# Gate and up projections of the FFN: seven-product block multiplication on two of the eight K chunks, with 512-wide units

A Trainium2 kernel in Tile, reviewed for correctness before it was run.

## The reference

~~~python
import jax, jax.numpy as jnp
from jax import lax
import numpy as np
D_MODEL = 2048
BATCH = 1
SEQ = 256
DEPTH = 2
N_MIXERS = 2
N_ATTN_LAYERS = (DEPTH + N_MIXERS - 1) // N_MIXERS
N_RNN_LAYERS = DEPTH // N_MIXERS
GRID_W = 64
ROPE_THETA = 10000.0
HEAD_DIM = 128
N_Q_HEADS = D_MODEL // HEAD_DIM
N_KV_HEADS = 4
GQA_GROUP = N_Q_HEADS // N_KV_HEADS
Q_BLOCK = 128
ROPE_AXIS_DIM = HEAD_DIM // 2
ROPE_FREQS = ROPE_AXIS_DIM // 2
QKV_DIM = (N_Q_HEADS + 2 * N_KV_HEADS) * HEAD_DIM
D_RNN = D_MODEL
RNN_BLOCK_W = 256
RNN_BLOCKS = D_RNN // RNN_BLOCK_W
CONV_W = 4
CONV_LEFT = 2
CONV_RIGHT = CONV_W - 1 - CONV_LEFT
LRU_C = 8.0
D_FF = -(-8 * D_MODEL // (3 * 256)) * 256
EPS = 1e-6
kernel_name = "hybrid_axial_gqa_rglru_encoder"
def rms_norm(x, g):
    xf = x.astype(jnp.float32)
    y = xf * lax.rsqrt(jnp.mean(xf * xf, axis=-1, keepdims=True) + EPS)
    return (y * g.astype(jnp.float32)).astype(x.dtype)
def axial_rope_tables(seq_len):
    rows_n = seq_len // GRID_W
    freqs = ROPE_THETA ** (-jnp.arange(ROPE_FREQS, dtype=jnp.float32) / ROPE_FREQS)
    row_ang = jnp.arange(rows_n, dtype=jnp.float32)[:, None, None] * freqs
    col_ang = jnp.arange(GRID_W, dtype=jnp.float32)[None, :, None] * freqs
    shape = (rows_n, GRID_W, ROPE_FREQS)
    ang = jnp.stack([jnp.broadcast_to(row_ang, shape), jnp.broadcast_to(col_ang, shape)], axis=-2)
    ang = ang.reshape(seq_len, 2, ROPE_FREQS)
    return jnp.cos(ang), jnp.sin(ang)
def apply_axial_rope(x, cos, sin):
    xr = x.astype(jnp.float32).reshape(*x.shape[:-1], 2, 2, ROPE_FREQS)
    x1, x2 = xr[..., 0, :], xr[..., 1, :]
    c = cos[None, :, None]
    s = sin[None, :, None]
    out = jnp.stack([x1 * c - x2 * s, x2 * c + x1 * s], axis=-2)
    return out.reshape(x.shape).astype(x.dtype)
def attention_mixer(h, w_qkv, q_gain, k_gain, w_o, cos, sin):
    b, s, _ = h.shape
    qkv = h @ w_qkv
    q, k, v = jnp.split(qkv, [N_Q_HEADS * HEAD_DIM, (N_Q_HEADS + N_KV_HEADS) * HEAD_DIM], axis=-1)
    q = q.reshape(b, s, N_Q_HEADS, HEAD_DIM)
    k = k.reshape(b, s, N_KV_HEADS, HEAD_DIM)
    v = v.reshape(b, s, N_KV_HEADS, HEAD_DIM)
    q = apply_axial_rope(rms_norm(q, q_gain), cos, sin) * (HEAD_DIM ** -0.5)
    k = apply_axial_rope(rms_norm(k, k_gain), cos, sin)
    n_blocks = s // Q_BLOCK
    qb = q.reshape(b, n_blocks, Q_BLOCK, N_KV_HEADS, GQA_GROUP, HEAD_DIM).transpose(1, 0, 2, 3, 4, 5)
    def one_block(q_blk):
        sc = jnp.einsum('bqkgd,bskd->bkgqs', q_blk, k).astype(jnp.float32)
        p = jax.nn.softmax(sc, axis=-1).astype(v.dtype)
        return jnp.einsum('bkgqs,bskd->bqkgd', p, v)
    o = lax.map(one_block, qb)
    o = o.transpose(1, 0, 2, 3, 4, 5).reshape(b, s, N_Q_HEADS * HEAD_DIM)
    return o @ w_o
def depthwise_conv_centred(x, w, bias):
    y = lax.conv_general_dilated(
        x, w[:, None, :], window_strides=(1,), padding=[(CONV_LEFT, CONV_RIGHT)],
        dimension_numbers=('NWC', 'WIO', 'NWC'), feature_group_count=x.shape[-1])
    return y + bias
def block_diag_linear(x, w, bias):
    b, s, _ = x.shape
    xb = x.reshape(b, s, RNN_BLOCKS, RNN_BLOCK_W)
    return jnp.einsum('bsni,nij->bsnj', xb, w).reshape(b, s, D_RNN) + bias
def rg_lru(x, w_a, b_a, w_i, b_i, lam, reverse):
    xf = x.astype(jnp.float32)
    r = jax.nn.sigmoid(block_diag_linear(xf, w_a, b_a).astype(jnp.float32))
    i = jax.nn.sigmoid(block_diag_linear(xf, w_i, b_i).astype(jnp.float32))
    log_a = -LRU_C * r * jax.nn.softplus(-lam.astype(jnp.float32))
    a = jnp.exp(log_a)
    u = jnp.sqrt(-jnp.expm1(2.0 * log_a)) * (i * xf)
    def combine(e1, e2):
        a1, b1 = e1
        a2, b2 = e2
        return a1 * a2, a2 * b1 + b2
    _, hs = lax.associative_scan(combine, (a, u), axis=1, reverse=reverse)
    return hs
def recurrent_mixer(h, w_in, conv_w, conv_b, w_a, b_a, w_i, b_i, lam, w_out):
    xy = h @ w_in
    xb, yb = jnp.split(xy, 2, axis=-1)
    yb = jax.nn.gelu(yb, approximate=True)
    xb = depthwise_conv_centred(xb, conv_w, conv_b)
    h_fwd = rg_lru(xb, w_a[0], b_a[0], w_i[0], b_i[0], lam[0], reverse=False)
    h_bwd = rg_lru(xb, w_a[1], b_a[1], w_i[1], b_i[1], lam[1], reverse=True)
    out = (h_fwd + h_bwd).astype(h.dtype) * yb
    return out @ w_out
def swiglu(h, w_gate, w_up, w_down):
    return (jax.nn.silu(h @ w_gate) * (h @ w_up)) @ w_down
def setup_inputs(seed: int = 0) -> dict:
    key = jax.random.key(seed)
    ks = jax.random.split(key, 24)
    f32 = jnp.float32
    def nrm(k, shape, fan_in):
        return jax.random.normal(k, shape, f32) * (fan_in ** -0.5)
    def small(k, shape, scale=0.01):
        return jax.random.normal(k, shape, f32) * scale
    u = jax.random.uniform(ks[15], (N_RNN_LAYERS, 2, D_RNN), f32, minval=0.9, maxval=0.999)
    s_lam = u ** (1.0 / LRU_C)
    rnn_lambda = jnp.log(s_lam) - jnp.log1p(-s_lam)
    return {
        "x": jax.random.normal(ks[0], (BATCH, SEQ, D_MODEL), f32),
        "norm_mix": 1.0 + small(ks[1], (DEPTH, D_MODEL), 0.02),
        "norm_ffn": 1.0 + small(ks[2], (DEPTH, D_MODEL), 0.02),
        "attn_w_qkv": nrm(ks[3], (N_ATTN_LAYERS, D_MODEL, QKV_DIM), D_MODEL),
        "attn_q_gain": 1.0 + small(ks[4], (N_ATTN_LAYERS, HEAD_DIM), 0.02),
        "attn_k_gain": 1.0 + small(ks[5], (N_ATTN_LAYERS, HEAD_DIM), 0.02),
        "attn_w_o": nrm(ks[6], (N_ATTN_LAYERS, N_Q_HEADS * HEAD_DIM, D_MODEL), N_Q_HEADS * HEAD_DIM),
        "rnn_w_in": nrm(ks[7], (N_RNN_LAYERS, D_MODEL, 2 * D_RNN), D_MODEL),
        "rnn_conv_w": nrm(ks[8], (N_RNN_LAYERS, CONV_W, D_RNN), CONV_W),
        "rnn_conv_b": small(ks[9], (N_RNN_LAYERS, D_RNN)),
        "rnn_w_a": nrm(ks[10], (N_RNN_LAYERS, 2, RNN_BLOCKS, RNN_BLOCK_W, RNN_BLOCK_W), RNN_BLOCK_W),
        "rnn_b_a": small(ks[11], (N_RNN_LAYERS, 2, D_RNN)),
        "rnn_w_i": nrm(ks[12], (N_RNN_LAYERS, 2, RNN_BLOCKS, RNN_BLOCK_W, RNN_BLOCK_W), RNN_BLOCK_W),
        "rnn_b_i": small(ks[13], (N_RNN_LAYERS, 2, D_RNN)),
        "rnn_lambda": rnn_lambda,
        "rnn_w_out": nrm(ks[14], (N_RNN_LAYERS, D_RNN, D_MODEL), D_RNN),
        "ffn_w_gate": nrm(ks[16], (DEPTH, D_MODEL, D_FF), D_MODEL),
        "ffn_w_up": nrm(ks[17], (DEPTH, D_MODEL, D_FF), D_MODEL),
        "ffn_w_down": nrm(ks[18], (DEPTH, D_FF, D_MODEL), D_FF),
    }
def reference(x, norm_mix, norm_ffn, attn_w_qkv, attn_q_gain, attn_k_gain, attn_w_o,
              rnn_w_in, rnn_conv_w, rnn_conv_b, rnn_w_a, rnn_b_a, rnn_w_i, rnn_b_i,
              rnn_lambda, rnn_w_out, ffn_w_gate, ffn_w_up, ffn_w_down):
    seq_len = x.shape[1]
    cos, sin = axial_rope_tables(seq_len)
    for i in range(DEPTH):
        j = i // N_MIXERS
        h = rms_norm(x, norm_mix[i])
        if i % N_MIXERS == 0:
            mix = attention_mixer(h, attn_w_qkv[j], attn_q_gain[j], attn_k_gain[j], attn_w_o[j], cos, sin)
        else:
            mix = recurrent_mixer(h, rnn_w_in[j], rnn_conv_w[j], rnn_conv_b[j], rnn_w_a[j], rnn_b_a[j],
                                  rnn_w_i[j], rnn_b_i[j], rnn_lambda[j], rnn_w_out[j])
        x = x + mix
        x = x + swiglu(rms_norm(x, norm_ffn[i]), ffn_w_gate[i], ffn_w_up[i], ffn_w_down[i])
    return x
_drawn_inputs = setup_inputs
def setup_inputs(seed=0):
    import zlib
    import numpy as np
    out = dict(_drawn_inputs(seed))
    spreads = {}
    factors = {'norm_mix': 3.765,
     'norm_ffn': 2.669,
     'attn_q_gain': 8.0,
     'attn_k_gain': 8.0,
     'rnn_b_a': 44.938,
     'rnn_b_i': 32.626,
     'rnn_conv_b': 3.228}
    for name, (base, spread) in spreads.items():
        noise = np.random.default_rng([zlib.crc32(name.encode()), seed]).standard_normal(out[name].shape)
        drawn = base * np.exp(spread * noise) if base else spread * noise
        out[name] = __import__('jax').numpy.asarray(drawn.astype(out[name].dtype))
    for name, factor in factors.items():
        out[name] = (out[name] * factor).astype(out[name].dtype)
    return out
~~~

## The kernel before

This version passed the check below.

~~~python
from contextlib import ExitStack
from functools import partial
import numpy as np
import concourse.bacc as bacc
import concourse.bass as bass
import concourse.tile as tile
from concourse import mybir
from concourse._compat import with_exitstack
from concourse.bass_utils import run_bass_kernel_spmd
F32 = mybir.dt.float32
F32R = mybir.dt.float32r
AF = mybir.ActivationFunctionType
ALU = mybir.AluOpType
AX = mybir.AxisListType
P = 128
S = 256
D = 2048
KT = D // P
NQ = 16
NKV = 4
GROUP = NQ // NKV
NBLK = 8
DFF = 5632
PARTS = [16, 14, 14]
HALF = 8
CHUNK = HALF * P
WIDE = 512
NW = D // WIDE
COMMON = {"nsq", "ssq", "nm", "nr", "rsq_s"}
EPS = 1e-6
LRU_C = 8.0
GRID_W = 64
WARM = 11
FIRST = 26
ONES = 12
NORM = 9
TURN = 8
SPREAD = 22
ROTATE = (6, 10, 14, 18)
KEYS = (42, 45, 48, 51)
VALUE = 30
USUAL = (17, 22, 17, 8, 9)
LATE = ((10, 23, 15, 13, 9), (5, 15, 17, 9, 5))
GATE_BUFS = 4
WHEN = (18, 25, 32, 39, 42, 46, 50, 54, 58, 60, 62, 64, 66, 70, 74)
WHEN_LAST = (5, 9, 13, 17, 19, 20, 21, 24, 24, 25, 26, 27, 33, 39, 39)
PK = {}
_o = 0
for _n, _w in (
    ("norm_mix", 32), ("gains", 2), ("norm_ffn", 32), ("conv_w", 64), ("conv_b", 16),
    ("b_a", 32), ("b_i", 32), ("lam", 32),
):
    PK[_n] = _o
    _o += _w
PKW = _o
PK0 = 34
AXES = [64 * a + 32 * h + f for h in range(2) for a in range(2) for f in range(32)]
@with_exitstack
def trunk(ctx, tc, w, out):
    nc = tc.nc
    act, dve, pool, pe, sync = nc.scalar, nc.vector, nc.gpsimd, nc.tensor, nc.sync
    cst = ctx.enter_context(tc.tile_pool(name="cst", bufs=1))
    wp = ctx.enter_context(tc.tile_pool(name="wp", bufs=3))
    xp = ctx.enter_context(tc.tile_pool(name="xp", bufs=16))
    tp = ctx.enter_context(tc.tile_pool(name="tp", bufs=2))
    scope = [tp]
    ps_a = ctx.enter_context(tc.tile_pool(name="ps_a", bufs=4, space=bass.MemoryType.PSUM))
    ps_m = ctx.enter_context(tc.tile_pool(name="ps_m", bufs=4, space=bass.MemoryType.PSUM))
    uid = [0]
    def nm(s):
        uid[0] += 1
        return f"{s}_{uid[0]}"
    def tmp(tag, shape=(P, S), dt=F32, bufs=2):
        pl = tp if tag in COMMON else scope[-1]
        return pl.tile(list(shape), dt, tag=tag, name=nm(tag), bufs=bufs)
    newest = {}
    def follow(i, j):
        tc.add_manual_dep(
            i.ins, j.ins.name,
            mybir.DependencyInfo(mybir.DependencyClass.NoSync, mybir.DependencyReason.DATA),
            reason="order",
        )
    def load_half(src, pieces=1, then=None):
        raw = wp.tile([P, CHUNK], F32, tag="raw", name=nm("raw"), bufs=5)
        hi = wp.tile([P, CHUNK], F32R, tag="hi", name=nm("hi"), bufs=5)
        lo = wp.tile([P, CHUNK], F32R, tag="lo", name=nm("lo"), bufs=5)
        newest["load"] = sync.dma_start(out=raw.rearrange("p (a b) -> p a b", a=src.shape[1]), in_=src)
        for i in range(pieces):
            sl = slice(i * CHUNK // pieces, (i + 1) * CHUNK // pieces)
            if i == pieces - 1 and then:
                then()
            newest["cast"] = act.copy(hi[:, sl], raw[:, sl])
            dve.tensor_tensor(lo[:, sl], raw[:, sl], hi[:, sl].bitcast(F32), ALU.subtract)
        return hi, lo
    def halves(src):
        return [src[:, a : a + HALF, :] for a in range(0, KT, HALF)]
    def pairs(src):
        return [src[c] for c in range(src.shape[0])]
    def out_order(src):
        groups = [pairs(src[g]) for g in range(NW)]
        return groups[0][:-1] + groups[1][:-1] + groups[0][-1:] + groups[1][-1:] + sum(groups[2:], [])
    def ffn_order(l):
        at = np.cumsum([0] + PARTS) // 2
        units = [pairs(w[f"w_gu{l}"][i]) for i in range(at[-1])]
        seq = units[: at[1]]
        for p in range(len(PARTS)):
            more = units[at[p + 1] : at[p + 2]] if p + 1 < len(PARTS) else []
            seq += more[:1] + [pairs(w[f"w_down{l}_{p}"][g]) for g in range(NW)] + more[1:]
        return sum(seq, [])
    order = [w["w_k"][i] for i in range(2 * KT // 4)]
    order += sum((halves(w["w_qv"][h % 20]) for h in range(NQ, NQ + 20)), [])
    order += out_order(w["w_o"]) + ffn_order(0)
    for b in range(-1, NBLK):
        xin = range(2 * b + 2, 2 * b + 4) if b + 1 < NBLK else []
        yin = range(KT + 2 * b, KT + 2 * b + 2) if b >= 0 else []
        both = [halves(w["w_in"][c]) for c in (*xin, *yin)]
        order += sum(zip(*both), ()) if b < 0 else sum(both, [])
    order += out_order(w["w_out"]) + ffn_order(1)
    taken = [0]
    def half():
        n = taken[0]
        taken[0] += 1
        if n == 0:
            return load_half(order[n], 2, partial(load_x, 0, 4))
        if n < KT // 2 and n % 2 == 0:
            load_x(2 * n, 4)
        if n == KT // 2 - 2:
            load_tables()
        got = load_half(order[n])
        if n == KT // 2 + 1:
            follow(sync.dma_start(out=x_tm, in_=w["xt"]), newest["load"])
        if n in (KT // 2 + 2, KT // 2 + 3):
            token_squares(n - KT // 2 - 2)
        return got
    def narrow():
        hi, lo = half()
        return [(hi[:, i * P : (i + 1) * P], lo[:, i * P : (i + 1) * P]) for i in range(HALF)]
    clock = [0]
    waiting = []
    def later(delay, fn):
        waiting.append((clock[0] + delay, fn))
    def step():
        clock[0] += 1
        due = [i for i, (t, _) in enumerate(waiting) if t <= clock[0]]
        if due:
            waiting.pop(due[0])[1]()
    def flush():
        while waiting:
            waiting.pop(0)[1]()
    def new_acc():
        return ps_a.tile([P, 2 * S], F32, tag="acc", name=nm("acc"))
    TURNED = ((0, 0), (0, 1), (1, 1), (1, 0))
    def blocks(acc, wt, xs, k0, total=KT):
        for i in range(0, len(wt), 2):
            last = k0 + i + 2 == total
            for n, (j, part) in enumerate(TURNED):
                k, w, stop = k0 + i + j, wt[i + j][part], last and n == 3
                if part:
                    pe.matmul(acc[:, S:], w, xs[k][:, :S], start=False, stop=stop)
                else:
                    pe.matmul(acc, w, xs[k], start=(k == 0), stop=stop)
                if n % 2:
                    step()
    def project(xs):
        acc = new_acc()
        for k0 in range(0, len(xs), HALF):
            blocks(acc, narrow(), xs, k0, len(xs))
        return acc
    def three(o, hi, lo, x, start, stop):
        pe.matmul(o, hi, x[:, :S], start=start, stop=False)
        pe.matmul(o, hi, x[:, S:], start=False, stop=False)
        pe.matmul(o, lo, x[:, :S], start=False, stop=stop)
    def project_sums(xs, n):
        banks = [new_acc() for _ in range(n)]
        for k0 in range(0, KT, HALF):
            for bank in banks:
                for k, (hi, lo) in enumerate(narrow(), k0):
                    three(bank[:, :S], hi, lo, xs[k], k == 0, k == KT - 1)
                    step()
        return [(bank[:, :S], bank[:, S:]) for bank in banks]
    def wide(accs, xs, k0, total):
        hi, lo = half()
        for j in range(CHUNK // WIDE):
            k = k0 + j
            wh, wl = (t[:, j * WIDE : (j + 1) * WIDE] for t in (hi, lo))
            for a in range(2):
                xh, xl = xs[k][:, a * P : (a + 1) * P], xs[k][:, S + a * P : S + (a + 1) * P]
                pe.matmul(accs[a], xh, wh, start=k == 0, stop=False)
                pe.matmul(accs[a], xl, wh, start=False, stop=False)
                step()
                pe.matmul(accs[a], xh, wl, start=False, stop=k == total - 1)
                step()
    def wide_project(xs, total):
        accs = [new_acc() for _ in range(2)]
        for k0 in range(0, total, 2):
            wide(accs, xs, k0, total)
        return accs
    def add_residual(g, accs, norm):
        for a in range(2):
            o = x_tm[:, a, g * WIDE : (g + 1) * WIDE]
            dve.tensor_tensor(o, o, accs[a], ALU.add)
        if norm is not None:
            norm.add(g)
    def output(xs, ready, norm, close):
        front = [[new_acc() for _ in range(2)] for _ in range(2)]
        for accs in front:
            for k0 in range(0, ready, 2):
                wide(accs, xs, k0, KT)
        flush()
        close()
        for g in range(NW):
            if g < 2:
                wide(front[g], xs, ready, KT)
            add_residual(g, front[g] if g < 2 else wide_project(xs, KT), norm)
        norm.finish()
    def evac(acc, tag):
        t = tmp(tag, bufs=4)
        act.copy(t, acc[:, S:])
        dve.tensor_tensor(t, acc[:, :S], t, ALU.add)
        return t
    def split(dst, src):
        dve.tensor_copy(dst[:, :S], src)
        dve.tensor_tensor(dst[:, S:], src, dst[:, :S].bitcast(F32), ALU.subtract)
    x_tm = cst.tile([P, 2, D], F32, tag="x", name="x")
    ident = cst.tile([P, P], F32, tag="ident", name="ident")
    pk = cst.tile([P, PKW], F32, tag="pk", name="pk")
    at = ctx.enter_context(ExitStack())
    ap = at.enter_context(tc.tile_pool(name="ap", bufs=2))
    scope.append(ap)
    xq = [ap.tile([P, 4, S], F32, tag=f"xq{k}", name=f"xq{k}", bufs=1) for k in range(KT // 4)]
    cn = ap.tile([P, 2 * S], F32, tag="cn", name="cn", bufs=1)
    ones = cst.tile([P, P], F32, tag="ones", name="ones")
    act.dma_start(out=pk[:, :PK0], in_=w["pk"][:, :PK0])
    pool.memset(ones, 1.0)
    idle = ps_m.tile([P, P], F32, tag="pm", name=nm("pm"))
    for i in range(WARM):
        pe.matmul(idle, ones, ones, start=True, stop=True)
    rope_c, rope_s = cn[:, :S], cn[:, S:]
    def col(name, i):
        o = PK[name] + i
        return pk[:, o : o + 1]
    class Norm:
        def __init__(self, gname, gofs):
            self.g = (gname, gofs)
            self.xs = []
            self.ss = tmp("ssq", (P, 2, NW))
        def scale(self, src):
            k = len(self.xs)
            g = col(self.g[0], self.g[1] + k)
            t = xp.tile([P, 2 * S], F32R, tag="xg", name=nm("xg"), bufs=16)
            act.activation(t[:, :S], src, AF.Copy, scale=g)
            dve.scalar_tensor_tensor(t[:, S:], src, g, t[:, :S].bitcast(F32), ALU.mult, ALU.subtract)
            self.xs.append(t)
        def square(self, g, a):
            sq = tmp("nsq", (P, WIDE))
            o = x_tm[:, a, g * WIDE : (g + 1) * WIDE]
            return act.activation(sq, o, AF.Square, accum_out=self.ss[:, a, g : g + 1])
        def add(self, g):
            later(TURN, partial(self.turn, g))
            for a in range(2):
                self.square(g, a)
        def turn(self, g):
            for i in range(2):
                pst = ps_m.tile([P, 2, S], F32, tag="pm", name=nm("pm"))
                for j in range(2):
                    c = g * WIDE + (2 * i + j) * P
                    for a in range(2):
                        pe.transpose(pst[:, j, a * P : (a + 1) * P], x_tm[:, a, c : c + P], ident)
                for j in range(2):
                    self.scale(pst[:, j, :])
        def mean(self):
            ms = tmp("nm", (P, 2))
            dve.tensor_reduce(ms, self.ss, AX.X, ALU.add)
            return ms
        def finish(self):
            ms = self.mean()
            dve.tensor_scalar(ms, ms, 1.0 / D, EPS, ALU.mult, ALU.add)
            self.r = rsqrt(ms, "nr")
        def spread(self):
            dg, pst = tmp("dg", bufs=1), ps_m.tile([P, 2 * S], F32, tag="pm", name=nm("pm"))
            for a in range(2):
                sl = slice(a * P, a * P + P)
                dve.tensor_scalar(dg[:, sl], ident, self.r[:, a : a + 1], None, ALU.mult)
                pe.matmul(pst[:, sl], ones, dg[:, sl], start=True, stop=True)
            self.row = tmp("row", bufs=1)
            act.copy(self.row, pst[:, :S])
    def rsqrt(v, tag):
        shape = v.shape
        r = tmp(tag, shape)
        t = tmp("rsq_t" if shape[1] == S else "rsq_s", shape)
        table_act(t, v, AF.Ln)
        table_act(r, t, AF.Exp, scale=-0.5)
        dve.tensor_tensor(t, v, r, ALU.mult)
        dve.scalar_tensor_tensor(t, t, -0.5, r, ALU.mult, ALU.mult)
        dve.scalar_tensor_tensor(r, t, 1.5, r, ALU.add, ALU.mult)
        return r
    prev = [None]
    def table_op(i):
        if prev[0] is not None:
            follow(i, prev[0])
        prev[0] = i
    def table_act(*a, **k):
        table_op(act.activation(*a, **k))
    def ln_exp_tables():
        table_op(act.preload_act_table_set("natural_log_exp_and_others"))
    ln_exp_tables()
    n0 = Norm("norm_mix", 0)
    def load_x(k0, n):
        a = k0 % 4
        sync.dma_start(out=xq[k0 // 4][:, a : a + n, :], in_=w["x"][:, k0 : k0 + n, :])
        for k in range(n):
            n0.scale(xq[k0 // 4][:, a + k, :])
    eb = ap.tile([P, S], F32, tag="eb", name="eb", bufs=1)
    ebt = ap.tile([P, 2], F32, tag="ebt", name="ebt", bufs=1)
    gq = ap.tile([P, 1], F32, tag="gq", name="gq", bufs=1)
    rope = []
    r_t = []
    def token_squares(g):
        for i in range(NW):
            follow(n0.square(2 * g + i // 2, i % 2), newest["cast"])
    def load_tables():
        sync.dma_start(out=cn, in_=w["cn"][:, : 2 * S])
        sync.dma_start(out=ident, in_=w["cn"][:, 2 * S :])
        dve.tensor_scalar(gq, col("gains", 0), float(P) ** -0.5, None, ALU.mult)
        tabs = [ap.tile([P, S], F32, tag=f"rope{k}", name=f"rope{k}", bufs=1) for k in range(2)]
        for t, src in zip(tabs, (rope_c, rope_s)):
            act.activation(t, src, AF.Copy, scale=gq)
        for src in (rope_c, rope_s):
            act.activation(src, src, AF.Copy, scale=col("gains", 1))
        rope.extend([tabs, (rope_c, rope_s)])
    def first_rms():
        ms = n0.mean()
        dve.tensor_scalar(ebt, ms, EPS / D, EPS * EPS, ALU.mult, ALU.add)
        dg = eb
        for a in range(2):
            dve.tensor_scalar(dg[:, a * P : (a + 1) * P], ident, ebt[:, a : a + 1], None, ALU.mult)
        dve.tensor_scalar(ms, ms, 1.0 / D, EPS, ALU.mult, ALU.add)
        r_t.append(rsqrt(ms, "rt0"))
        keys_values()
        def over_tokens():
            pst = ps_m.tile([P, 2 * S], F32, tag="pm", name=nm("pm"))
            for a in range(2):
                sl = slice(a * P, a * P + P)
                pe.matmul(pst[:, sl], ones, dg[:, sl], start=True, stop=True)
            act.copy(eb, pst[:, :S])
        later(ONES, over_tokens)
    k_acc = [new_acc() for _ in range(NKV)]
    for i in range(2 * KT // 4):
        wt = narrow()
        for j in range(2):
            blocks(k_acc[2 * (i % 2) + j], wt[4 * j : 4 * j + 4], n0.xs, 4 * (i // 2))
    later(FIRST, first_rms)
    def rope_sum(y, tabs, dst, eng=pool):
        c, s = tabs
        b = tmp("hb")
        for i in range(2):
            j = 1 - i
            eng.tensor_tensor(b[64 * j : 64 * j + 64], y[64 * i : 64 * i + 64], s[64 * i : 64 * i + 64], ALU.mult)
        eng.tensor_tensor(dst, y, c, ALU.mult)
        eng.tensor_tensor(dst, dst, b, ALU.add)
    def key(h, acc):
        y = evac(acc, "hy")
        sq = tmp("hsq" if h < 2 else "hq")
        pair = tmp("pr", (P, 2, S)) if h % 2 == 0 else None
        kf.extend([pair[:, i, :] for i in range(2)] if pair is not None else [])
        def rotate():
            act.activation(sq, y, AF.Square)
            rope_sum(y, rope[1], kf[h], dve)
        def stage():
            pst = ps_m.tile([P, 2 * S], F32, tag="pm", name=nm("pm"))
            pe.matmul(pst[:, :S], ones, sq, start=True, stop=True)
            v = tmp("fg")
            dve.scalar_tensor_tensor(v, pst[:, :S], 1.0 / P, eb, ALU.mult, ALU.add)
            dve.tensor_tensor(kf[h], kf[h], rsqrt(v, "fu"), ALU.mult)
            split(kT[h], kf[h])
        later(ROTATE[h], rotate)
        later(KEYS[h], stage)
    kf = []
    kT, vt = [], []
    def keys_values():
        kv = [ap.tile([P, 2, 2 * S], F32R, tag=f"xq{k}", name=f"kv{k}", bufs=1) for k in range(KT // 4)]
        kT.extend(kv[h // 2][:, h % 2, :] for h in range(NKV))
        vt.extend(kv[2 + h // 2][:, h % 2, :].rearrange("p (a b d) -> p a b d", a=2, b=2) for h in range(NKV))
    for h in range(NKV):
        key(h, k_acc[h])
    def value(h, acc):
        t = evac(acc, "hy")
        def stage():
            pst = ps_m.tile([P, 2 * S], F32, tag="pm", name=nm("pm"))
            for a in range(2):
                pe.transpose(pst[:, a * P : (a + 1) * P], t[:, a * P : (a + 1) * P], ident)
            for a in range(2):
                src, r = pst[:, a * P : (a + 1) * P], r_t[0][:, a : a + 1]
                act.activation(vt[h][:, 0, a, :], src, AF.Copy, scale=r)
                dve.scalar_tensor_tensor(vt[h][:, 1, a, :], src, r, vt[h][:, 0, a, :].bitcast(F32), ALU.mult, ALU.subtract)
        later(VALUE, stage)
    for h in range(NKV):
        value(h, project(n0.xs))
    sync.dma_start(out=pk[:, PK0:], in_=w["pk"][:, PK0:])
    def attend(h, acc, dst):
        late = h >= NQ - 1
        eng = dve if late else pool
        d_sum, d_sc, d_turn, d_val, d_split = LATE[h - NQ] if h >= NQ - 2 else USUAL
        g = h // GROUP
        y = evac(acc, "hy")
        q = tmp("hq")
        rope_sum(y, rope[0], q, eng)
        qs = tmp("qs", (P, 2 * S), F32R)
        ms = tmp("ms", (P, 2))
        def sums():
            yt = ps_m.tile([P, 2, P], F32, tag="pm", name=nm("pm"))
            for a in range(2):
                pe.transpose(yt[:, a, :], y[:, a * P : (a + 1) * P], ident)
            for a in range(2):
                act.activation(yt[:, a, :], yt[:, a, :], AF.Square, accum_out=ms[:, a : a + 1])
        def scores():
            sc = ps_m.tile([P, 2, S], F32, tag="pm", name=nm("pm"))
            for a in range(2):
                three(sc[:, a, :], qs[:, a * P : (a + 1) * P], qs[:, S + a * P : S + (a + 1) * P], kT[g], True, True)
            v = tmp("hv2", (P, 2))
            dve.scalar_tensor_tensor(v, ms, 1.0 / P, ebt, ALU.mult, ALU.add)
            f = rsqrt(v, "hf2")
            mx = tmp("mx", (P, 2))
            dve.tensor_reduce(mx, sc, AX.X, ALU.max, negate=True)
            dve.tensor_tensor(mx, mx, f, ALU.mult)
            pr = tmp("pr", (P, 2, S))
            sm = tmp("sm", (P, 2))
            for a in range(2):
                o = slice(a, a + 1)
                table_act(pr[:, a, :], sc[:, a, :], AF.Exp, bias=mx[:, o], scale=f[:, o], accum_out=sm[:, o])
            rs = tmp("rs", (P, 2))
            dve.reciprocal(rs, sm)
            for a in range(2):
                eng.tensor_scalar(pr[:, a, :], pr[:, a, :], rs[:, a : a + 1], 1.0, ALU.mult, ALU.mult)
            def turn():
                pt = ps_m.tile([P, 2, S], F32, tag="pm", name=nm("pm"))
                for b in range(2):
                    for a in range(2):
                        pe.transpose(pt[:, b, a * P : (a + 1) * P], pr[:, a, b * P : (b + 1) * P], ident)
                pT = tmp("pT", (P, 2, 2 * S), F32R)
                act.copy(pT[:, :, :S], pt)
                dve.tensor_tensor(pT[:, :, S:], pt, pT[:, :, :S].bitcast(F32), ALU.subtract)
                def values():
                    po = ps_m.tile([P, 2 * S], F32, tag="pm", name=nm("pm"))
                    for b in range(2):
                        three(po[:, :S], vt[g][:, 0, b, :], vt[g][:, 1, b, :], pT[:, b, :], b == 0, b == 1)
                    split(dst, po[:, :S])
                later(d_val, values)
            later(d_turn, turn)
        later(d_split, partial(split, qs, q))
        later(d_sum, sums)
        later(d_sc, scores)
    def act_pair():
        return xp.tile([P, 2, 2 * S], F32R, tag="act", name=nm("act"), bufs=9)
    def act_tiles(n):
        return [t[:, i, :] for t in [act_pair() for _ in range(n // 2)] for i in range(2)]
    o_t = act_tiles(NQ)
    for h in range(NQ):
        attend(h, project(n0.xs), o_t[h])
    cs = cst.tile([P, 32], F32, tag="cs", name="cs")
    ncs = cst.tile([P, 32], F32, tag="ncs", name="ncs")
    def decay_constants():
        lam = pk[:, PK["lam"] : PK["lam"] + 32]
        e, s, s2, q = (tmp(f"lr{i}", (P, 32), bufs=1) for i in range(4))
        dve.tensor_scalar(s, lam, -1.0, None, ALU.mult)
        dve.tensor_tensor(e, lam, s, ALU.max)
        table_act(e, e, AF.Exp, scale=-1.0)
        dve.tensor_scalar(s2, e, 2.0, None, ALU.add)
        dve.reciprocal(s2, s2)
        dve.tensor_tensor(e, e, s2, ALU.mult)
        dve.tensor_tensor(s2, e, e, ALU.mult)
        dve.tensor_scalar(q, s2, 2.0 / 15.0, 2.0 / 13.0, ALU.mult, ALU.add)
        for d in (11, 9, 7, 5, 3, 1):
            dve.tensor_tensor(q, q, s2, ALU.mult)
            dve.tensor_scalar(q, q, 2.0 / d, None, ALU.add)
        dve.tensor_tensor(q, q, e, ALU.mult)
        dve.scalar_tensor_tensor(q, s, 0.0, q, ALU.max, ALU.add)
        dve.tensor_scalar(cs, q, LRU_C, None, ALU.mult)
        dve.tensor_scalar(ncs, q, -LRU_C, None, ALU.mult)
    def end_attention():
        decay_constants()
        at.close()
        scope.pop()
    nf = Norm("norm_ffn", 0)
    output(o_t, KT - 2, nf, end_attention)
    def ffn(norm, nxt):
        ft = ExitStack()
        scope.append(ft.enter_context(tc.tile_pool(name="fp", bufs=2)))
        def unit():
            accs = wide_project(norm.xs, KT)
            h, t = tmp("fh", (P, 2, S)), act_pair()
            for a in range(2):
                r = norm.r[:, a : a + 1]
                sg = tmp("fs")
                table_act(sg, accs[a][:, :S], AF.Silu, scale=r)
                dve.scalar_tensor_tensor(h[:, a, :], accs[a][:, S:], r, sg, ALU.mult, ALU.mult)
            turned, ht = tmp("ft", (P, 2, S)), tmp("ht", (P, 2, S))
            dve.transpose(turned, h)
            for i in range(4):
                of = turned[32 * i : 32 * i + 32].rearrange("p a (k j c) -> p k a j c", k=2, j=4)
                for j in range(4):
                    to = ht[32 * j : 32 * j + 32].rearrange("p k (a i c) -> p k a i c", a=2, i=4)
                    act.copy(to[:, :, :, i, :], of[:, :, :, j, :])
            act.copy(t[:, :, :S], ht)
            dve.tensor_tensor(t[:, :, S:], ht, t[:, :, :S].bitcast(F32), ALU.subtract)
            return [t[:, 0, :], t[:, 1, :]]
        hid = sum((unit() for _ in range(PARTS[0] // 2)), [])
        for p in range(len(PARTS)):
            last = p == len(PARTS) - 1
            cur = hid
            hid = [] if last else unit()
            for g in range(NW):
                add_residual(g, wide_project(cur, PARTS[p]), nxt if last else None)
                if last and nxt is None:
                    sl = slice(g * WIDE, (g + 1) * WIDE)
                    for a in range(2):
                        sync.dma_start(out=out[:, a, sl], in_=x_tm[:, a, sl])
            if not last:
                hid += sum((unit() for _ in range(PARTS[p + 1] // 2 - 1)), [])
        if nxt is not None:
            nxt.finish()
        scope.pop()
        ft.close()
    nr = Norm("norm_mix", KT)
    ffn(nf, nr)
    rt = ctx.enter_context(ExitStack())
    scope.append(rt.enter_context(tc.tile_pool(name="rp", bufs=2)))
    later(SPREAD, nr.spread)
    def conv_branch(ct, bank):
        acc, run = bank
        b = tmp("cb", (P, S + 4))
        pool.memset(b[:, 0:2], 0.0)
        pool.memset(b[:, S + 2 : S + 4], 0.0)
        dve.tensor_tensor(b[:, 2 : S + 2], acc, nr.row, ALU.mult)
        xc = tmp("xc", bufs=4)
        act.activation(run, b[:, 0:S], AF.Identity, bias=col("conv_b", ct), scale=col("conv_w", ct))
        for k in range(1, 4):
            o = xc if k == 3 else run
            dve.scalar_tensor_tensor(o, b[:, k : k + S], col("conv_w", KT * k + ct), run, ALU.mult, ALU.add)
        xs = tmp("xs", (P, 2 * S), F32R, bufs=4)
        split(xs, xc)
        return xc, xs
    def gelu_branch(ct):
        acc, y = project_sums(nr.xs, 1)[0]
        if ct >= KT - 2:
            y = tmp("gl")
        dve.tensor_tensor(y, acc, nr.row, ALU.mult)
        return y
    gate_w = {}
    def load_gates(n):
        if n >= 4 * NBLK:
            return
        b, g = divmod(n, 4)
        lo = tmp("glo", (P, 4, P), F32R, bufs=GATE_BUFS)
        hi = tmp("ghi", (P, 4, P), F32R, bufs=GATE_BUFS)
        raw = tmp("graw", (P, 4, P), bufs=2)
        sync.dma_start(out=raw, in_=w["w_gates"][b, :, 4 * g : 4 * g + 4, :])
        act.copy(hi, raw)
        pool.tensor_tensor(lo, raw, hi[:].bitcast(F32), ALU.subtract)
        gate_w[n] = hi, lo
    class Block:
        def __init__(self, b):
            self.b = b
            self.eng = pool if b < NBLK - 1 else dve
            self.xcs, self.ys = [], []
            self.gate, self.th, self.hs = {}, {}, {}
        def gelu(self):
            for y in self.ys:
                table_act(y, y, AF.Gelu_apprx_tanh)
        def gates(self, g):
            b = self.b
            hi, lo = gate_w.pop(4 * b + g)
            pst = ps_m.tile([P, 2 * S], F32, tag="pm", name=nm("pm"))
            for j in range(2):
                o = pst[:, j * S : (j + 1) * S]
                for k in range(2):
                    m = 2 * k + j
                    x = self.xcs[k][1]
                    three(o, hi[:, m, :], lo[:, m, :], x, k == 0, k == 1)
            load_gates(4 * b + g + GATE_BUFS)
            for j in range(2):
                bias = col("b_a" if g < 2 else "b_i", (g % 2) * KT + 2 * b + j)
                sg = tmp(f"sg{g}")
                table_act(sg, pst[:, j * S : (j + 1) * S], AF.Sigmoid, bias=bias)
                if g >= 2:
                    pool.tensor_tensor(sg, sg, self.xcs[j][0], ALU.mult)
                else:
                    self.th[g, j] = pst[:, j * S : (j + 1) * S]
                    c = g * KT + 2 * b + j
                    table_act(self.th[g, j], sg, AF.Tanh, scale=cs[:, c : c + 1])
                self.gate[g, j] = sg
        def decay(self, d, j):
            a, th, c = self.gate[d, j], self.th[d, j], d * KT + 2 * self.b + j
            table_act(a, a, AF.Exp, scale=ncs[:, c : c + 1])
            q = tmp("sq", bufs=4)
            act.activation(q, a, AF.Square)
            dve.scalar_tensor_tensor(th, q, 1.0, th, ALU.add, ALU.mult)
        def scan(self, d, j):
            a, th = self.gate[d, j], self.th[d, j]
            table_act(th, th, AF.Sqrt)
            dve.tensor_tensor(th, th, self.gate[2 + d, j], ALU.mult)
            h = tmp("h", bufs=4)
            if d == 0:
                dve.tensor_tensor_scan(h, a, th, 0.0, ALU.mult, ALU.add)
            else:
                dve.tensor_tensor_scan(h[:, ::-1], a[:, ::-1], th[:, ::-1], 0.0, ALU.mult, ALU.add)
                self.eng.tensor_tensor(self.hs[j], self.hs[j], h, ALU.add)
            self.hs.setdefault(j, h)
        def finish(self, j):
            y = self.ys[j]
            dve.tensor_tensor(y, self.hs[j], y, ALU.mult)
            split(g_t[2 * self.b + j], y)
    g_t = act_tiles(KT)
    units = [(d, j) for j in range(2) for d in range(2)]
    blk = nxt = None
    for b in range(-1, NBLK):
        blk, nxt = nxt, Block(b + 1) if b + 1 < NBLK else None
        if blk:
            work = [partial(blk.gates, g) for g in range(4)]
            work += [partial(blk.decay, *u) for u in units]
            work += [partial(blk.scan, *u) for u in units]
            work += [blk.gelu] + [partial(blk.finish, j) for j in range(2)]
            when = WHEN if nxt else WHEN_LAST
            for t, fn in zip(when, work):
                later(t, fn)
        if nxt:
            banks = [] if blk else project_sums(nr.xs, 2)
            nxt.xcs = [
                conv_branch(2 * b + 2 + i, banks[i] if banks else project_sums(nr.xs, 1)[0]) for i in range(2)
            ]
            if not blk:
                for g in range(GATE_BUFS):
                    load_gates(g)
        if blk:
            blk.ys = [gelu_branch(2 * b + i) for i in range(2)]
    def end_recurrence():
        rt.close()
        scope.pop()
    nf = Norm("norm_ffn", KT)
    output(g_t, KT - 2, nf, end_recurrence)
    ffn(nf, None)
def _tiles(a):
    k, n = a.shape
    return np.ascontiguousarray(a.reshape(k // P, P, n // P, P).transpose(2, 1, 0, 3))
def _wide(a):
    k, n = a.shape
    return np.ascontiguousarray(a.reshape(k // (2 * P), 2, P, n // WIDE, WIDE).transpose(3, 0, 2, 1, 4))
def _feat(a):
    return a.reshape(-1, P).T
def _consts():
    f = np.float32
    nf = P // 4
    freqs = f(10000.0) ** (-np.arange(nf, dtype=f) / f(nf))
    p = np.array(AXES)
    t = np.arange(S)
    axis, half, fr = p // 64, (p % 64) // 32, freqs[p % 32]
    pos = np.where(axis[:, None] == 0, (t // GRID_W)[None, :], (t % GRID_W)[None, :]).astype(f)
    ang = pos * fr[:, None]
    sgn = np.where(half == 0, f(1.0), f(-1.0))[:, None]
    eye = np.eye(P, dtype=f)
    return np.ascontiguousarray(np.concatenate([np.cos(ang), np.sin(ang) * sgn, eye], 1).astype(f))
def kernel(**inp):
    inp = {k: np.asarray(v) for k, v in inp.items()}
    pk = np.concatenate(
        [
            _feat(inp["norm_mix"]), np.stack([inp["attn_q_gain"][0], inp["attn_k_gain"][0]], 1)[AXES],
            _feat(inp["norm_ffn"]), _feat(inp["rnn_conv_w"][0]),
            _feat(inp["rnn_conv_b"][0]), _feat(inp["rnn_b_a"][0]), _feat(inp["rnn_b_i"][0]),
            _feat(inp["rnn_lambda"][0]),
        ],
        1,
    )
    w_qkv = inp["attn_w_qkv"][0]
    heads = np.arange((NQ + NKV) * P).reshape(-1, P)[:, AXES].reshape(-1)
    w_qk, w_v = w_qkv[:, heads], w_qkv[:, (NQ + NKV) * P :]
    w_k = w_qk[:, NQ * P :].reshape(4, 4, P, 2, 2, P).transpose(0, 3, 2, 4, 1, 5)
    w_k = np.ascontiguousarray(w_k).reshape(8, P, HALF, P)
    arr = {
        "x": np.ascontiguousarray(inp["x"][0].reshape(S, KT, P).transpose(2, 1, 0)),
        "xt": np.ascontiguousarray(inp["x"][0].reshape(2, P, D).transpose(1, 0, 2)),
        "pk": np.ascontiguousarray(pk),
        "cn": _consts(),
        "w_qv": _tiles(np.concatenate([w_qk[:, : NQ * P], w_v], 1)),
        "w_k": w_k,
        "w_o": _wide(inp["attn_w_o"][0]),
        "w_in": _tiles(inp["rnn_w_in"][0]),
        "w_out": _wide(inp["rnn_w_out"][0]),
    }
    gates = np.concatenate([inp["rnn_w_a"][0], inp["rnn_w_i"][0]], 0)
    gates = gates.reshape(4, NBLK, 2, P, 2, P).transpose(1, 3, 0, 2, 4, 5)
    arr["w_gates"] = np.ascontiguousarray(gates).reshape(NBLK, P, 16, P)
    for l in range(2):
        both = np.stack([inp[f"ffn_w_{m}"][l].reshape(D, -1, S) for m in ("gate", "up")], 2)
        arr[f"w_gu{l}"] = _wide(both.reshape(D, -1))
        r0 = 0
        for p, n in enumerate(PARTS):
            arr[f"w_down{l}_{p}"] = _wide(inp["ffn_w_down"][l][r0 * P : (r0 + n) * P])
            r0 += n
    nc = bacc.Bacc("TRN2", target_bir_lowering=False, num_devices=1)
    w = {n: nc.dram_tensor(f"in_{n}_dram", a.shape, F32, kind="ExternalInput").ap() for n, a in arr.items()}
    out = nc.dram_tensor("out_0_dram", (P, 2, D), F32, kind="ExternalOutput").ap()
    with tile.TileContext(nc, schedule_with_timeline_sim=True) as tc:
        with tc.manual_schedule(engines={mybir.EngineType.PE}):
            trunk(tc, w, out)
    r = run_bass_kernel_spmd(nc, [{f"in_{n}_dram": a for n, a in arr.items()}], core_ids=[0])
    got = np.asarray(r.results[0]["out_0_dram"])
    return np.ascontiguousarray(got.transpose(1, 0, 2)).reshape(1, S, D)
~~~

## The change

The FFN gate and up projections are the largest matmul work, so two of the eight K chunks (`SEVEN = (0, 4)`) now use a Winograd-style scheme with seven block products instead of eight. Weight sums are built in `load_seven` and activation sums in `Norm.form`. Four shared products collect in `ps_m` banks and are combined on VectorE, while the four direct outputs collect in `ps_a`. Units grow to four hidden tiles, the parts become 16, 16 and 12, and buffer counts are trimmed so that everything still fits in SBUF.

~~~diff
--- before.py
+++ after.py
@@ -20,9 +20,11 @@
 NKV = 4
 GROUP = NQ // NKV
 NBLK = 8
 DFF = 5632
-PARTS = [16, 14, 14]
+PARTS = [16, 16, 12]
+UNIT = 4
+SEVEN = (0, 4)
 HALF = 8
 CHUNK = HALF * P
 WIDE = 512
 NW = D // WIDE
@@ -91,18 +93,43 @@
                 then()
             newest["cast"] = act.copy(hi[:, sl], raw[:, sl])
             dve.tensor_tensor(lo[:, sl], raw[:, sl], hi[:, sl].bitcast(F32), ALU.subtract)
         return hi, lo
+    def load_seven(srcs):
+        raw, hi, lo = ([wp.tile([P, 2, WIDE], dt, tag=t, name=nm(t), bufs=5) for _ in range(2)]
+                       for t, dt in (("raw", F32), ("hi", F32R), ("lo", F32R)))
+        for r, src in zip(raw, srcs):
+            sync.dma_start(out=r, in_=src)
+        sums, hs, ls = (tmp(t, (P, 4, WIDE), dt, bufs=1) for t, dt in (("ws", F32), ("wsh", F32R), ("wsl", F32R)))
+        (b11, b21), (b12, b22) = ([r[:, j, :] for j in range(2)] for r in raw)
+        t1, t3, t2, t4 = (sums[:, i, :] for i in range(4))
+        act.copy(hi[0], raw[0])
+        dve.tensor_tensor(lo[0], raw[0], hi[0][:].bitcast(F32), ALU.subtract)
+        for o, x, y in ((t1, b11, b12), (t3, b12, b22), (t2, t1, b22), (t4, t2, b21)):
+            dve.tensor_tensor(o, x, y, ALU.add)
+        act.copy(hi[1][:, 1, :], b22)
+        dve.tensor_tensor(lo[1][:, 1, :], b22, hi[1][:, 1, :].bitcast(F32), ALU.subtract)
+        for i in range(2):
+            sl = slice(2 * i, 2 * i + 2)
+            act.copy(hs[:, sl, :], sums[:, sl, :])
+            dve.tensor_tensor(ls[:, sl, :], sums[:, sl, :], hs[:, sl, :].bitcast(F32), ALU.subtract)
+        got = {f"t{n}": (hs[:, i, :], ls[:, i, :]) for i, n in enumerate((1, 3, 2, 4))}
+        for n, i, j in (("b11", 0, 0), ("b21", 0, 1), ("b22", 1, 1)):
+            got[n] = hi[i][:, j, :], lo[i][:, j, :]
+        return got
     def halves(src):
         return [src[:, a : a + HALF, :] for a in range(0, KT, HALF)]
     def pairs(src):
         return [src[c] for c in range(src.shape[0])]
     def out_order(src):
         groups = [pairs(src[g]) for g in range(NW)]
         return groups[0][:-1] + groups[1][:-1] + groups[0][-1:] + groups[1][-1:] + sum(groups[2:], [])
     def ffn_order(l):
-        at = np.cumsum([0] + PARTS) // 2
-        units = [pairs(w[f"w_gu{l}"][i]) for i in range(at[-1])]
+        at = np.cumsum([0] + PARTS) // UNIT
+        units = []
+        for i in range(at[-1]):
+            both = [(w[f"w_gate{l}"][i, c], w[f"w_up{l}"][i, c]) for c in range(KT // 2)]
+            units.append(sum(([b] if c in SEVEN else list(b) for c, b in enumerate(both)), []))
         seq = units[: at[1]]
         for p in range(len(PARTS)):
             more = units[at[p + 1] : at[p + 2]] if p + 1 < len(PARTS) else []
             seq += more[:1] + [pairs(w[f"w_down{l}_{p}"][g]) for g in range(NW)] + more[1:]
@@ -125,9 +152,9 @@
         if n < KT // 2 and n % 2 == 0:
             load_x(2 * n, 4)
         if n == KT // 2 - 2:
             load_tables()
-        got = load_half(order[n])
+        got = (load_seven if isinstance(order[n], tuple) else load_half)(order[n])
         if n == KT // 2 + 1:
             follow(sync.dma_start(out=x_tm, in_=w["xt"]), newest["load"])
         if n in (KT // 2 + 2, KT // 2 + 3):
             token_squares(n - KT // 2 - 2)
@@ -177,20 +204,24 @@
                 for k, (hi, lo) in enumerate(narrow(), k0):
                     three(bank[:, :S], hi, lo, xs[k], k == 0, k == KT - 1)
                     step()
         return [(bank[:, :S], bank[:, S:]) for bank in banks]
-    def wide(accs, xs, k0, total):
+    def block(xs, k, a):
+        return tuple(xs[k][:, s + a * P : s + (a + 1) * P] for s in (0, S))
+    def product(o, x, wt, start, stop):
+        (xh, xl), (wh, wl) = x, wt
+        pe.matmul(o, xh, wh, start=start, stop=False)
+        pe.matmul(o, xl, wh, start=False, stop=False)
+        step()
+        pe.matmul(o, xh, wl, start=False, stop=stop)
+        step()
+    def wide(accs, xs, k0, total, begun=False):
         hi, lo = half()
         for j in range(CHUNK // WIDE):
             k = k0 + j
             wh, wl = (t[:, j * WIDE : (j + 1) * WIDE] for t in (hi, lo))
             for a in range(2):
-                xh, xl = xs[k][:, a * P : (a + 1) * P], xs[k][:, S + a * P : S + (a + 1) * P]
-                pe.matmul(accs[a], xh, wh, start=k == 0, stop=False)
-                pe.matmul(accs[a], xl, wh, start=False, stop=False)
-                step()
-                pe.matmul(accs[a], xh, wl, start=False, stop=k == total - 1)
-                step()
+                product(accs[a], block(xs, k, a), (wh, wl), k == 0 and not begun, k == total - 1)
     def wide_project(xs, total):
         accs = [new_acc() for _ in range(2)]
         for k0 in range(0, total, 2):
             wide(accs, xs, k0, total)
@@ -243,17 +274,18 @@
         def __init__(self, gname, gofs):
             self.g = (gname, gofs)
             self.xs = []
             self.ss = tmp("ssq", (P, 2, NW))
+            self.forms = {}
         def scale(self, src):
             k = len(self.xs)
             g = col(self.g[0], self.g[1] + k)
             t = xp.tile([P, 2 * S], F32R, tag="xg", name=nm("xg"), bufs=16)
             act.activation(t[:, :S], src, AF.Copy, scale=g)
             dve.scalar_tensor_tensor(t[:, S:], src, g, t[:, :S].bitcast(F32), ALU.mult, ALU.subtract)
             self.xs.append(t)
         def square(self, g, a):
-            sq = tmp("nsq", (P, WIDE))
+            sq = tmp("nsq", (P, WIDE), bufs=1)
             o = x_tm[:, a, g * WIDE : (g + 1) * WIDE]
             return act.activation(sq, o, AF.Square, accum_out=self.ss[:, a, g : g + 1])
         def add(self, g):
             later(TURN, partial(self.turn, g))
@@ -267,8 +299,24 @@
                     for a in range(2):
                         pe.transpose(pst[:, j, a * P : (a + 1) * P], x_tm[:, a, c : c + P], ident)
                 for j in range(2):
                     self.scale(pst[:, j, :])
+                if self.g[0] == "norm_ffn" and 2 * g + i in SEVEN:
+                    self.form(2 * g + i, pst)
+        def form(self, c, src):
+            v, t = tmp("fv", (P, 2, S), bufs=1), tmp("fw", (P, 4, P), bufs=1)
+            for j in range(2):
+                act.activation(v[:, j, :], src[:, j, :], AF.Copy, scale=col(self.g[0], self.g[1] + 2 * c + j))
+            (a11, a21), (a12, a22) = ([v[:, j, a * P : (a + 1) * P] for a in range(2)] for j in range(2))
+            for i, x, y, op in (
+                (0, a21, a22, ALU.subtract), (1, a11, a21, ALU.subtract),
+                (2, t[:, 0, :], a11, ALU.subtract), (3, a12, t[:, 2, :], ALU.add),
+            ):
+                pool.tensor_tensor(t[:, i, :], x, y, op)
+            hi, lo = (tmp(f"f{n}", (P, 4, P), F32R, bufs=len(SEVEN)) for n in "hl")
+            act.copy(hi, t)
+            dve.tensor_tensor(lo, t, hi[:].bitcast(F32), ALU.subtract)
+            self.forms[c] = [(hi[:, i, :], lo[:, i, :]) for i in range(4)]
         def mean(self):
             ms = tmp("nm", (P, 2))
             dve.tensor_reduce(ms, self.ss, AX.X, ALU.add)
             return ms
@@ -449,12 +497,12 @@
             later(d_turn, turn)
         later(d_split, partial(split, qs, q))
         later(d_sum, sums)
         later(d_sc, scores)
-    def act_pair():
-        return xp.tile([P, 2, 2 * S], F32R, tag="act", name=nm("act"), bufs=9)
+    def act_four():
+        return xp.tile([P, UNIT, 2 * S], F32R, tag="act", name=nm("act"), bufs=5)
     def act_tiles(n):
-        return [t[:, i, :] for t in [act_pair() for _ in range(n // 2)] for i in range(2)]
+        return [t[:, i, :] for t in [act_four() for _ in range(n // UNIT)] for i in range(UNIT)]
     o_t = act_tiles(NQ)
     for h in range(NQ):
         attend(h, project(n0.xs), o_t[h])
     cs = cst.tile([P, 32], F32, tag="cs", name="cs")
@@ -476,36 +524,64 @@
         dve.tensor_tensor(q, q, e, ALU.mult)
         dve.scalar_tensor_tensor(q, s, 0.0, q, ALU.max, ALU.add)
         dve.tensor_scalar(cs, q, LRU_C, None, ALU.mult)
         dve.tensor_scalar(ncs, q, -LRU_C, None, ALU.mult)
+    ft = []
+    def begin_ffn():
+        scope.pop()
+        ft.append(ExitStack())
+        scope.append(ft[0].enter_context(tc.tile_pool(name="fp", bufs=2)))
     def end_attention():
         decay_constants()
         at.close()
-        scope.pop()
+        begin_ffn()
     nf = Norm("norm_ffn", 0)
     output(o_t, KT - 2, nf, end_attention)
     def ffn(norm, nxt):
-        ft = ExitStack()
-        scope.append(ft.enter_context(tc.tile_pool(name="fp", bufs=2)))
+        def bank():
+            return ps_m.tile([P, 2 * S], F32, tag="pm", name=nm("pm"))
         def unit():
-            accs = wide_project(norm.xs, KT)
-            h, t = tmp("fh", (P, 2, S)), act_pair()
-            for a in range(2):
-                r = norm.r[:, a : a + 1]
-                sg = tmp("fs")
-                table_act(sg, accs[a][:, :S], AF.Silu, scale=r)
-                dve.scalar_tensor_tensor(h[:, a, :], accs[a][:, S:], r, sg, ALU.mult, ALU.mult)
-            turned, ht = tmp("ft", (P, 2, S)), tmp("ht", (P, 2, S))
+            xs, r = norm.xs, [norm.r[:, a : a + 1] for a in range(2)]
+            m1, p5, p7, p6 = (bank() for _ in range(4))
+            c11, c21, c12, c22 = (new_acc() for _ in range(4))
+            for c in range(KT // 2):
+                if c not in SEVEN:
+                    for accs in ((c11, c21), (c12, c22)):
+                        wide(accs, xs, 2 * c, KT, begun=accs[0] is c11 or c > 1)
+                    continue
+                wt, first, end = half(), c == SEVEN[0], c == SEVEN[-1]
+                n1, n3, n2, n4 = norm.forms[c]
+                a11, a12, a22 = block(xs, 2 * c, 0), block(xs, 2 * c + 1, 0), block(xs, 2 * c + 1, 1)
+                for o, x, y in ((m1, a11, "b11"), (p5, n1, "t1"), (p7, n3, "t3"), (p6, n2, "t2")):
+                    product(o, x, wt[y], first, end)
+                for o, x, y in ((c21, a22, "t4"), (c11, a12, "b21"), (c12, n4, "b22")):
+                    product(o, x, wt[y], first, False)
+                if end:
+                    base, v, u, x = (tmp(f"e{i}", (P, 2 * S), bufs=1) for i in range(4))
+                    act.copy(base, m1)
+                    dve.tensor_tensor(u, base, p6, ALU.add)
+                    dve.tensor_tensor(v, u, p5, ALU.subtract)
+                    dve.tensor_tensor(u, u, p7, ALU.add)
+                    dve.tensor_tensor(x, u, p5, ALU.subtract)
+            h = tmp("hid", (P, 2, 2 * S), bufs=1)
+            for o, y, b in ((base, base, c11), (u, u, c21)):
+                dve.tensor_tensor(o, y, b, ALU.add)
+            for a, (o, y, b) in enumerate(((base, v, c12), (u, x, c22))):
+                table_act(o, o, AF.Silu, scale=r[a])
+                dve.tensor_tensor(h[:, a, :], b, y, ALU.subtract)
+                dve.scalar_tensor_tensor(h[:, a, :], h[:, a, :], r[a], o, ALU.mult, ALU.mult)
+            turned, t = tmp("turned", (P, 2, 2 * S), bufs=1), act_four()
             dve.transpose(turned, h)
+            ht = h.rearrange("p a (b c) -> p (a b) c", c=S)
             for i in range(4):
-                of = turned[32 * i : 32 * i + 32].rearrange("p a (k j c) -> p k a j c", k=2, j=4)
+                of = turned[32 * i : 32 * i + 32].rearrange("p a (k j c) -> p k a j c", k=UNIT, j=4)
                 for j in range(4):
                     to = ht[32 * j : 32 * j + 32].rearrange("p k (a i c) -> p k a i c", a=2, i=4)
                     act.copy(to[:, :, :, i, :], of[:, :, :, j, :])
             act.copy(t[:, :, :S], ht)
             dve.tensor_tensor(t[:, :, S:], ht, t[:, :, :S].bitcast(F32), ALU.subtract)
-            return [t[:, 0, :], t[:, 1, :]]
-        hid = sum((unit() for _ in range(PARTS[0] // 2)), [])
+            return [t[:, k, :] for k in range(UNIT)]
+        hid = sum((unit() for _ in range(PARTS[0] // UNIT)), [])
         for p in range(len(PARTS)):
             last = p == len(PARTS) - 1
             cur = hid
             hid = [] if last else unit()
@@ -515,13 +591,13 @@
                     sl = slice(g * WIDE, (g + 1) * WIDE)
                     for a in range(2):
                         sync.dma_start(out=out[:, a, sl], in_=x_tm[:, a, sl])
             if not last:
-                hid += sum((unit() for _ in range(PARTS[p + 1] // 2 - 1)), [])
+                hid += sum((unit() for _ in range(PARTS[p + 1] // UNIT - 1)), [])
         if nxt is not None:
             nxt.finish()
         scope.pop()
-        ft.close()
+        ft.pop().close()
     nr = Norm("norm_mix", KT)
     ffn(nf, nr)
     rt = ctx.enter_context(ExitStack())
     scope.append(rt.enter_context(tc.tile_pool(name="rp", bufs=2)))
@@ -634,9 +710,9 @@
         if blk:
             blk.ys = [gelu_branch(2 * b + i) for i in range(2)]
     def end_recurrence():
         rt.close()
-        scope.pop()
+        begin_ffn()
     nf = Norm("norm_ffn", KT)
     output(g_t, KT - 2, nf, end_recurrence)
     ffn(nf, None)
 def _tiles(a):
@@ -689,10 +765,10 @@
     gates = np.concatenate([inp["rnn_w_a"][0], inp["rnn_w_i"][0]], 0)
     gates = gates.reshape(4, NBLK, 2, P, 2, P).transpose(1, 3, 0, 2, 4, 5)
     arr["w_gates"] = np.ascontiguousarray(gates).reshape(NBLK, P, 16, P)
     for l in range(2):
-        both = np.stack([inp[f"ffn_w_{m}"][l].reshape(D, -1, S) for m in ("gate", "up")], 2)
-        arr[f"w_gu{l}"] = _wide(both.reshape(D, -1))
+        for m in ("gate", "up"):
+            arr[f"w_{m}{l}"] = _wide(inp[f"ffn_w_{m}"][l])
         r0 = 0
         for p, n in enumerate(PARTS):
             arr[f"w_down{l}_{p}"] = _wide(inp["ffn_w_down"][l][r0 * P : (r0 + n) * P])
             r0 += n
~~~

## The check

The check is the build for the chip, then a run in the instruction-level simulator with its race detector on. The run must end, and the outputs must be finite and agree with the reference within bounds. The ways it can end:

A. it passes
B. a data race: two accesses to the same memory (SBUF, PSUM or DRAM) that nothing orders, a PSUM bank conflict among them
C. a semaphore race: a wait that different increments can meet, or an increment or clear that is not ordered with a wait and can change what the wait sees
D. deadlock or hang: instructions wait on each other for ever, whether the build finds the cycle, the simulator stops, or the run times out
E. NaN or inf turns up in an output or on the way
F. wrong values: finite, but they differ from the reference by more than the check allows
G. a read of memory that was never written or still holds another tile's data, or an access out of bounds
H. the build refuses the kernel: no space, an operand or instruction that the hardware rules do not allow, or a check of the builder such as low-precision accumulation
I. the chip stops the program with an error

## The review, before the run

**Algebra (safe).** Take `b12` and `b21` negated, and `a12` and `a22` likewise, in the standard Winograd form. Then:
- `n1=a21-a22`, `n3=a11-a21`, `n2=n1-a11` and `n4=a12+n2` match the S terms, with `n4` sign-flipped.
- `t1..t4` match the T terms up to sign.
- C11 = m1 + c11, C21 = (m1+p6+p7) + c21, C12 = c12 − (m1+p6−p5), C22 = c22 − (m1+p6+p7−p5).

The code's `base`, `u`, `v` and `x` are exactly these. `forms` is unpacked as `n1, n3, n2, n4`, which agrees with the index order in `form`.

**Layouts and load order (safe).** `_wide` gives [11, 8, 128, 2, 512] for gate and for up. `ffn_order` emits a tuple for chunks 0 and 4 and gate, up otherwise, matching the `half()` calls. `at` is 0, 4, 8, 11. The transpose and copy back through `ht` regroup to four tiles of 256 tokens correctly.

**SBUF (tight but fits).** Persistent pools take about 152.4 KiB: wp 60, xg 32, act 40, cst 18.2, tp 2.2. `fp` adds 52, `ap` and `rp` about 54 each. The worst total is about 206.5 KiB. The Trainium skill's page on SBUF leaves about 208 KiB.

**SBUF slots (safe).** `act` needs four current tiles plus one ahead, and has five. `load_seven` takes two of five `raw`/`hi`/`lo` slots. The `bufs=1` sums wait only for earlier users of their slots.

**Scope (safe).** `begin_ffn` runs inside `output`'s `close()`, after `flush()`, so `form` and `load_seven` find `fp` open.

**PSUM slots in `ps_m` (the least trusted place).** `unit()` holds `m1, p5, p7, p6`, which are all four `ps_m` buffers. Each gets its slot at its first matmul in chunk 0. None can be released before `if end:` at chunk 4, because chunk 4 still accumulates into them.

Deferred work also draws on `ps_m`. `output` ends with `add_residual(3, ...)`, so `norm.add(3)` queues `later(TURN, partial(self.turn, g))` with `TURN = 8`. There is no `flush()` after that, and `finish()` makes no steps.

The first `unit()` follows, and `product` steps twice per call:
- m1 brings the count to 2, p5 to 4, p7 to 6 and p6 to 8.
- The eighth step, after p6's third matmul, runs `turn(3)`.

`turn(3)` asks for two more `pm` tiles and emits `pe.transpose` into them. PE runs under `tc.manual_schedule(engines={mybir.EngineType.PE})`, so these transposes precede every later matmul, chunk 4 included. The transpose waits for a `pm` slot. That slot waits for the chunk-4 products and their evacuation, and those products stand behind the transpose on PE. This is a cycle that the builder's slot allocation should report.

The old unit used only `ps_a`, so the same deferred turn was harmless. Layer 1 has the same sequence after `output(g_t, ...)`. Later units run with no deferred turn pending.

**PSUM start flags (second fault).** At chunk 0, of the four `ps_a` accumulators only `c21`, `c11` and `c12` get `start`. `c22` is first written in `wide` at chunk 1 with `k == 0 and not begun`. There k is 2, so start is never true and `begun` has no effect. The page on PSUM in the Trainium skill says such a matmul adds wherever earlier matmuls left the bit set. `c22` would therefore add onto the bank's previous contents, giving a stale read or wrong values. This appears only in a run, after the build.

**Races and numerics.** Tile orders accesses to the new buffers, and GpSimd in `form` touches only SBUF. The hi/lo split keeps enough precision for one level of sums. `hi[1][:, 0, :]` is never written and never read.

Chances: A 2%, B 1%, C 1%, D 69%, E 2%, F 10%, G 10%, H 4%, I 1%.

Forecast: D

## The result

The version deadlocked.

~~~text
DeadlockException: Deadlock detected!
Tile hi_693_3295 (needed by I-3298, InstTensorCopy from kernel.py::94) is waiting for a slot of tag 'hi' of pool 'wp' (bufs=5); all of that tag's slots are held by hi_670_3176, hi_671_3177, hi_684_3241, hi_687_3259, hi_690_3277.
Tile pm_677_3209 (needed by I-3210, InstMatmult from kernel.py::300) is waiting for a slot of tag 'pm' of pool 'ps_m' (bufs=4); all of that tag's slots are held by pm_660_3166, pm_661_3167, pm_662_3168, pm_663_3169.
Tile raw_714_3401 (needed by I-3404, InstDMACopy from kernel.py::89) is waiting for a slot of tag 'raw' of pool 'wp' (bufs=5); all of that tag's slots are held by raw_692_3294, raw_695_3312, raw_698_3330, raw_701_3348, raw_702_3349.
Tile wsh_708_3357 (needed by I-3367, InstTensorCopy from kernel.py::113) is waiting for a slot of tag 'wsh' of pool 'fp' (bufs=1); all of that tag's slots are held by wsh_675_3183.
If the tiles on a line above must be live at the same time, raise bufs= for their tag or give some of them another tag.
  line 778, in kernel: with tile.TileContext(nc, schedule_with_timeline_sim=True) as tc:
~~~

## The repair

A later version passed the same check. Against the failing version:

~~~diff
--- before.py
+++ after.py
@@ -37,6 +37,7 @@
 ONES = 12
 NORM = 9
 TURN = 8
+TURN_LAST = 84
 SPREAD = 22
 ROTATE = (6, 10, 14, 18)
 KEYS = (42, 45, 48, 51)
@@ -214,13 +215,14 @@
         step()
         pe.matmul(o, xh, wl, start=False, stop=stop)
         step()
-    def wide(accs, xs, k0, total, begun=False):
+    def wide(accs, xs, k0, total, fresh=None):
         hi, lo = half()
+        fresh = fresh or (k0 == 0, k0 == 0)
         for j in range(CHUNK // WIDE):
             k = k0 + j
             wh, wl = (t[:, j * WIDE : (j + 1) * WIDE] for t in (hi, lo))
             for a in range(2):
-                product(accs[a], block(xs, k, a), (wh, wl), k == 0 and not begun, k == total - 1)
+                product(accs[a], block(xs, k, a), (wh, wl), j == 0 and fresh[a], k == total - 1)
     def wide_project(xs, total):
         accs = [new_acc() for _ in range(2)]
         for k0 in range(0, total, 2):
@@ -288,7 +290,7 @@
             o = x_tm[:, a, g * WIDE : (g + 1) * WIDE]
             return act.activation(sq, o, AF.Square, accum_out=self.ss[:, a, g : g + 1])
         def add(self, g):
-            later(TURN, partial(self.turn, g))
+            later(TURN_LAST if self.g[0] == "norm_ffn" and g == NW - 1 else TURN, partial(self.turn, g))
             for a in range(2):
                 self.square(g, a)
         def turn(self, g):
@@ -545,8 +547,8 @@
             c11, c21, c12, c22 = (new_acc() for _ in range(4))
             for c in range(KT // 2):
                 if c not in SEVEN:
-                    for accs in ((c11, c21), (c12, c22)):
-                        wide(accs, xs, 2 * c, KT, begun=accs[0] is c11 or c > 1)
+                    wide((c11, c21), xs, 2 * c, KT, (False, False))
+                    wide((c12, c22), xs, 2 * c, KT, (False, c == 1))
                     continue
                 wt, first, end = half(), c == SEVEN[0], c == SEVEN[-1]
                 n1, n3, n2, n4 = norm.forms[c]
~~~

## Which parts matter

Each of these was run through the same check:

- only the part of the repair at lines 40 to 40 (from `SPREAD = 22`) of the failing version: deadlocked, as before
- only the part of the repair at lines 548 to 549 (from `for accs in ((c11, c21), (c12, c22)):`) of the failing version: deadlocked, as before
- the repair without its part at lines 291 to 291 (from `later(TURN, partial(self.turn, g))`) of the failing version: deadlocked, as before

## Why

**The lines.** `unit()` takes four `ps_m` tiles with `m1, p5, p7, p6 = (bank() for _ in range(4))`. The pool has `bufs=4`, so the unit takes all of it. The tiles are first written in chunk 0 and still collect products in chunk 4. They are read only under `if end:`. Meanwhile `later(TURN, partial(self.turn, g))` with `TURN = 8` leaves one deferred turn open when `output` ends. The last `add_residual` queues `turn(3)`, and no step or flush follows before the first unit.

**Order of events.** Each `product` makes two steps. The products into m1, p5, p7 and p6 make eight, so `turn(3)` is traced directly after the third matmul of p6. In code order:

1. The holders, m1, p5, p7 and p6, are written in chunk 0.
2. The waiter comes next: `pe.transpose(pst[:, j, a * P : (a + 1) * P], x_tm[:, a, c : c + P], ident)` into a fifth `pm` tile.
3. The instructions that would free the holders come last: the chunk 4 products, then `act.copy(base, m1)` and the tensor operations on p6, p5 and p7.

PE is scheduled by hand (`tc.manual_schedule(engines={mybir.EngineType.PE})`), so the chunk 4 products stand behind the transpose. The transpose waits for a slot, and the slot waits for products behind the transpose.

**The message agrees.** The names count out. Numbers 660 to 663 are the four banks and 664 to 667 the four accumulators. The first `load_seven` takes 668 to 676. The next name is `pm_677_3209`, the turn's tile, needed by a matmul instruction at line 300, the transpose.

The other three lines are consequences. `hi_670_3176`, `hi_671_3177` and `wsh_675_3183` belong to that `load_seven`. They are still needed by the c21, c11 and c12 products of chunk 0, which also stand behind the transpose. `hi_693_3295` belongs to the up half of chunk 2, `wsh_708_3357` to chunk 4 and `raw_714_3401` to chunk 5. More `wp` or `fp` buffers would therefore not break the cycle (not run).

**The repair.** The changed `later(...)` line delays the last `norm_ffn` turn by `TURN_LAST = 84` steps. Chunk 0 makes 14 steps, chunks 1 to 3 make 48 and chunk 4 makes 14, which is 76. Chunk 5 ends at 92. Step 84 closes the gate half of chunk 5, after the four banks have been evacuated. It also falls before chunk 6, which needs `xs[12]`, a tile that `turn(3)` appends. This is a cure: the wait now points only backwards. The repair without line 291 deadlocked as before, so within this repair that line is necessary. The constant alone, which nothing then uses, also deadlocked.

**The rest of the repair.** The `fresh` edits do not cure the deadlock: the repair without line 291, which keeps them all, deadlocked as before, and so did lines 548 to 549 alone. They mend a second fault that the deadlock hid. `c22` is first written in chunk 1 with `k == 0 and not begun`, where k is 2, so it never gets `start`. The repair gives it one at `c == 1`.

**Not settled.** No run joined line 291 and the constant without the `fresh` edits, so how the missing start would have failed is not run. Which of the two FFN layers the message names was not counted out; both have the same sequence.

## On a chip

As it stands nothing reaches the chip, because the build stops. If this order were emitted with waits in place, it should hang there too: the Trainium skill's page on TensorE says matmuls start and complete in program order, and its page on debugging hangs lists unsatisfiable waits as a usual cause. That is an inference and was not run.

## The review in hindsight

The review was right in both cause and letter. The step that decided it was counting the clock instead of trusting that the deferred turn was as harmless as in the old unit: "The eighth step, after p6's third matmul, runs `turn(3)`." It then joined three facts: the unit holds every `pm` slot, the holders are released only after chunk 4, and the hand-made PE order puts the transposes ahead of chunk 4. The tile names in the tool's message confirm that place exactly.

It also found the missing `start` on `c22`, which the repair mends, and rightly placed it behind the build failure. Its SBUF budget and block algebra agree with the repaired version, which keeps both and passes. No real flaw stands out. It did not work out the window into which the turn could be moved, after chunk 4 and before chunk 6.

## What to carry to other kernels

When a change makes a loop body hold every buffer of a pool over a long stretch, list all other users of that pool, callbacks queued by earlier code included, and count the step at which each one fires. On an engine whose order is fixed by hand, a request for a slot must come after those of that engine's instructions on which the slot's release depends. When moving the callback, check both ends of the window: after the release and before the first use of what it produces. In a deadlock message with several lines, look for the one whose holders are freed only by work behind the waiter; the others may be its backlog.
